# A change to a kernel

A Trainium2 kernel in Tile. Each change is traced through the code before it is run; then its result is given, and at the end why.

## The reference

~~~python
import jax, jax.numpy as jnp
from jax import lax
import numpy as np
D_MODEL = 1024
BATCH = 1
SEQ = 2048
DEPTH = 1
HEAD_DIM = 64
ATT_WIDTH = D_MODEL // 2
N_ATT_HEADS = ATT_WIDTH // HEAD_DIM
DIL_PATTERNS = ((128, 1), (512, 4), (2048, 16))
POOL_WIDTH = D_MODEL - ATT_WIDTH
POOL_WINDOWS = (2, 4, 8, 16)
N_POOL_GROUPS = len(POOL_WINDOWS)
POOL_GROUP_DIM = POOL_WIDTH // N_POOL_GROUPS
IN_WIDTH = 3 * ATT_WIDTH + POOL_WIDTH
MIX_WIDTH = ATT_WIDTH + POOL_WIDTH
D_FF = ((8 * D_MODEL // 3 + 127) // 128) * 128
CONV_WIDTH = 3
PLE_DIM = 256
EPS = 1e-6
kernel_name = "hybrid_dilated_attn_multiscale_pool_block"
def _rmsnorm(t, g):
    tf = t.astype(jnp.float32)
    inv = lax.rsqrt(jnp.mean(tf * tf, axis=-1, keepdims=True) + EPS)
    return (tf * inv * g.astype(jnp.float32)).astype(t.dtype)
def _alibi_slopes(n_heads):
    return jnp.exp2(-8.0 * (jnp.arange(n_heads, dtype=jnp.float32) + 1.0) / n_heads)
def _dilated_branch(q, k, v, slopes, window, dil):
    B, S, H, Dh = q.shape
    span = window // dil
    unit = span * dil
    Sp = -(-S // unit) * unit
    L = Sp // dil
    nb = L // span
    pad = ((0, 0), (0, Sp - S), (0, 0), (0, 0))
    def blocks(t):
        return jnp.pad(t, pad).reshape(B, nb, span, dil, H, Dh)
    def with_prev(t):
        prev = jnp.pad(t, ((0, 0), (1, 0), (0, 0), (0, 0), (0, 0), (0, 0)))[:, :nb]
        return jnp.concatenate([prev, t], axis=2)
    qb = blocks(q)
    kk = with_prev(blocks(k))
    vv = with_prev(blocks(v))
    s = jnp.einsum('bnqrhd,bnkrhd->bnrhqk', qb, kk,
                   preferred_element_type=jnp.float32)
    qi = jnp.arange(span)[:, None]
    kj = jnp.arange(2 * span)[None, :]
    diff = qi + span - kj
    blk = jnp.arange(nb)[:, None, None]
    valid = (diff >= 0) & (diff <= span) & (blk * span - span + kj[None] >= 0)
    dist = (diff * dil).astype(jnp.float32)
    s = s - slopes[:, None, None] * dist
    s = jnp.where(valid[:, None, None], s, -jnp.inf)
    m = jnp.max(s, axis=-1, keepdims=True)
    e = jnp.exp(s - m)
    den = jnp.sum(e, axis=-1)
    o = jnp.einsum('bnrhqk,bnkrhd->bnqrhd', e, vv.astype(jnp.float32))
    den_t = jnp.transpose(den, (0, 1, 4, 2, 3))
    m_t = jnp.transpose(m[..., 0], (0, 1, 4, 2, 3))
    o = o / den_t[..., None]
    o = o.reshape(B, Sp, H, Dh)[:, :S]
    return o, m_t.reshape(B, Sp, H)[:, :S], den_t.reshape(B, Sp, H)[:, :S]
def _dilated_attention(q, k, v, slopes):
    outs, maxes, dens = [], [], []
    for window, dil in DIL_PATTERNS:
        o, m, d = _dilated_branch(q, k, v, slopes, window, dil)
        outs.append(o)
        maxes.append(m)
        dens.append(d)
    o = jnp.stack(outs)
    m = jnp.stack(maxes)
    d = jnp.stack(dens)
    w = d * jnp.exp(m - jnp.max(m, axis=0, keepdims=True))
    w = w / jnp.sum(w, axis=0, keepdims=True)
    return jnp.sum(w[..., None] * o, axis=0)
def _multiscale_pool(u, pool_w, pool_scale):
    B, S, _ = u.shape
    ug = u.astype(jnp.float32).reshape(B, S, N_POOL_GROUPS, POOL_GROUP_DIM)
    cs0 = jnp.pad(jnp.cumsum(ug, axis=1), ((0, 0), (1, 0), (0, 0), (0, 0)))
    upper = cs0[:, 1:]
    t = jnp.arange(S)
    diffs = []
    for g, w in enumerate(POOL_WINDOWS):
        lower = jnp.pad(cs0[:, :, g], ((0, 0), (w - 1, 0), (0, 0)))[:, :S]
        count = jnp.minimum(t + 1, w).astype(jnp.float32)[None, :, None]
        diffs.append((upper[:, :, g] - lower) / count - ug[:, :, g])
    dlt = jnp.stack(diffs, axis=2).astype(u.dtype)
    y = jnp.einsum('bsgc,gce->bsge', dlt, pool_w)
    y = y * pool_scale.reshape(N_POOL_GROUPS, POOL_GROUP_DIM)
    return y.reshape(B, S, POOL_WIDTH)
def _shift(t, s):
    if s == 0:
        return t
    return jnp.pad(t, ((0, 0), (s, 0), (0, 0)))[:, :t.shape[1]]
def _causal_dwconv(t, w, b):
    y = b
    for kk in range(CONV_WIDTH):
        y = y + w[kk] * _shift(t, CONV_WIDTH - 1 - kk)
    return y
def setup_inputs(seed: int = 0) -> dict:
    key = jax.random.key(seed)
    ks = jax.random.split(key, 20)
    f32 = jnp.float32
    def nrm(k, shape, scale):
        return jax.random.normal(k, shape, f32) * scale
    return {
        "x": nrm(ks[0], (BATCH, SEQ, D_MODEL), 1.0),
        "p": nrm(ks[1], (DEPTH, BATCH, SEQ, PLE_DIM), 1.0),
        "ln_mix": 1.0 + nrm(ks[2], (DEPTH, D_MODEL), 0.02),
        "w_in": nrm(ks[3], (DEPTH, D_MODEL, IN_WIDTH), D_MODEL ** -0.5),
        "pool_w": nrm(ks[4], (DEPTH, N_POOL_GROUPS, POOL_GROUP_DIM, POOL_GROUP_DIM), POOL_GROUP_DIM ** -0.5),
        "pool_scale": 1.0 + nrm(ks[5], (DEPTH, POOL_WIDTH), 0.1),
        "w_out": nrm(ks[6], (DEPTH, MIX_WIDTH, D_MODEL), MIX_WIDTH ** -0.5),
        "ln_ffn": 1.0 + nrm(ks[7], (DEPTH, D_MODEL), 0.02),
        "w_up": nrm(ks[8], (DEPTH, D_MODEL, 2 * D_FF), D_MODEL ** -0.5),
        "conv_w": nrm(ks[9], (DEPTH, CONV_WIDTH, 2 * D_FF), CONV_WIDTH ** -0.5),
        "conv_b": nrm(ks[10], (DEPTH, 2 * D_FF), 0.02),
        "w_down": nrm(ks[11], (DEPTH, D_FF, D_MODEL), D_FF ** -0.5),
        "ln_ple": 1.0 + nrm(ks[12], (DEPTH, D_MODEL), 0.02),
        "w_ple_gate": nrm(ks[13], (DEPTH, D_MODEL, D_MODEL), D_MODEL ** -0.5),
        "w_ple": nrm(ks[14], (DEPTH, PLE_DIM, D_MODEL), PLE_DIM ** -0.5),
        "ln_final": 1.0 + nrm(ks[15], (D_MODEL,), 0.02),
    }
def reference(x, p, ln_mix, w_in, pool_w, pool_scale, w_out, ln_ffn, w_up, conv_w, conv_b,
              w_down, ln_ple, w_ple_gate, w_ple, ln_final):
    B, S, _ = x.shape
    slopes = _alibi_slopes(N_ATT_HEADS)
    h = x
    for i in range(DEPTH):
        hn = _rmsnorm(h, ln_mix[i])
        z = hn @ w_in[i]
        q = z[..., :ATT_WIDTH].reshape(B, S, N_ATT_HEADS, HEAD_DIM) * (HEAD_DIM ** -0.5)
        k = z[..., ATT_WIDTH:2 * ATT_WIDTH].reshape(B, S, N_ATT_HEADS, HEAD_DIM)
        v = z[..., 2 * ATT_WIDTH:3 * ATT_WIDTH].reshape(B, S, N_ATT_HEADS, HEAD_DIM)
        u = z[..., 3 * ATT_WIDTH:]
        att = _dilated_attention(q, k, v, slopes).reshape(B, S, ATT_WIDTH).astype(h.dtype)
        pool = _multiscale_pool(u, pool_w[i], pool_scale[i]).astype(h.dtype)
        h = h + jnp.concatenate([att, pool], axis=-1) @ w_out[i]
        hn = _rmsnorm(h, ln_ffn[i])
        up = _causal_dwconv(hn @ w_up[i], conv_w[i], conv_b[i])
        gate, val = jnp.split(up, 2, axis=-1)
        h = h + (jax.nn.silu(gate) * val) @ w_down[i]
        g = jax.nn.sigmoid(_rmsnorm(h, ln_ple[i]) @ w_ple_gate[i])
        h = h + g * (p[i] @ w_ple[i])
    return _rmsnorm(h, ln_final)
_drawn_inputs = setup_inputs
def setup_inputs(seed=0):
    import zlib
    import numpy as np
    out = dict(_drawn_inputs(seed))
    spreads = {}
    factors = {'ln_mix': 4.524, 'ln_ffn': 4.694, 'conv_b': 4.798, 'ln_ple': 8.0, 'ln_final': 2.861}
    for name, (base, spread) in spreads.items():
        noise = np.random.default_rng([zlib.crc32(name.encode()), seed]).standard_normal(out[name].shape)
        drawn = base * np.exp(spread * noise) if base else spread * noise
        out[name] = __import__('jax').numpy.asarray(drawn.astype(out[name].dtype))
    for name, factor in factors.items():
        out[name] = (out[name] * factor).astype(out[name].dtype)
    return out
~~~

## The kernel

This version passes the check below. Parts that the changes do not touch are left out, as marked.

~~~python
import itertools
import math
from contextlib import ExitStack
import concourse.bass as bass
import concourse.tile as tile
from concourse import mybir
from concourse.masks import make_identity
from concourse._compat import with_exitstack
F32 = mybir.dt.float32
F32R = mybir.dt.float32r
AF = mybir.ActivationFunctionType
ALU = mybir.AluOpType
PSUM = bass.MemoryType.PSUM
DRAM = bass.MemoryType.DRAM
P = 128
# ... lines 16 to 23 left out
CH = 512
# ... lines 25 to 44 left out
class Ticker:
    def __init__(self):
        self.todo = []
    def later(self, n, fn):
        self.todo.append([n, fn])
# ... lines 50 to 68 left out
def rms_scale(nc, g, st, acc, n=CH):
    nj = n // P
    accs = acc if isinstance(acc, list) else [acc]
    for j in range(nj):
        for i, a in enumerate(accs):
# ... lines 74 to 100 left out
def spread(nc, pool, g, bc, dgs, n=CH):
    nj = n // P
    for i, dg in enumerate(dgs):
# ... lines 104 to 136 left out
def phase_project(tc, g, xT, w_in, pool_w, rcnt):
    nc = tc.nc
    tk = g.ticker
    NZ, NV = 6, 3
    chunks = [(0, 256), (256, 256)] + [(t, CH) for t in range(CH, S, CH)]
    with ExitStack() as ctx:
# ... lines 143 to 166 left out
        def fetch(c, grp, k):
# ... lines 168 to 175 left out
            nc.sync.dma_start(raw, w_in[k * P : (k + 1) * P, grp * 512 : (grp + 1) * 512])
# ... lines 177 to 202 left out
                else:
                    xt = sb.tile([P, 4, CH], F32, tag="x", bufs=2, name=f"x{c}_{hf}")
                st.tiles.append(xt)
                m = 2 if c == 0 else 4
                for a in range(0, 4, m):
                    ka = slice(4 * hf + a, 4 * hf + a + m)
                    nc.sync.dma_start(xt[:, a : a + m, :n], xT[ka, :, t0 : t0 + n].rearrange("k p t -> p k t"))
                    if c == 0:
                        fetch_to(2 * hf + a // 2)
                st.xs += [xt[:, k, :] for k in range(4)]
            return st
        def square(st, k):
            if st.acc is None:
                st.acc = sb.tile([P, CH], F32, tag="acc", name="acc")
            eng = nc.gpsimd if st is first and k % 2 else None
            add_square(nc, sb, st.acc, st.xs[k][:, : st.n], k == 0, 1, zt if st is first else None, eng)
        def scale(st):
            st.pw = rms_scale(nc, g, psum1.tile([P, CH], F32, tag="st", name="st"), st.acc, st.n)
            st.dgs = spread_prep(nc, g, sb, st.pw, st.n)
        def spread_(st):
            st.inv = spread(nc, None, g, psum1.tile([P, CH], F32, tag="st", name="bc"), st.dgs, st.n)[:, : st.n]
        def norm_a(st, k):
            xk = st.xs[k][:, : st.n]
            if st.scaled:
                gain = g.vec[:, V_MIX + k : V_MIX + k + 1]
                nc.vector.scalar_tensor_tensor(xk, xk, gain, st.inv[:, : st.n], op0=ALU.mult, op1=ALU.mult)
            else:
                nc.vector.tensor_tensor(xk, xk, st.inv[:, : st.n], op=ALU.mult)
        def norm_b(st, k):
            hi = sb.tile([P, CH], F32R, tag="hnh", bufs=KD, name=f"hnh{k}")
            lo = sb.tile([P, CH], F32R, tag="hnl", bufs=KD, name=f"hnl{k}")
            n = st.n
            st.hn[k] = hi[:, :n], lo[:, :n]
            if st.scaled:
                nc.scalar.copy(hi, st.xs[k])
                st.low = lambda: nc.vector.tensor_tensor(lo, st.xs[k], fp(hi), op=ALU.subtract)
                return
            gain = g.vec[:, V_MIX + k : V_MIX + k + 1]
            nc.scalar.activation(hi[:, :n], st.xs[k][:, :n], AF.Copy, scale=gain)
            st.low = lambda: nc.vector.scalar_tensor_tensor(
                lo[:, :n], st.xs[k][:, :n], gain, fp(hi[:, :n]), op0=ALU.mult, op1=ALU.subtract
            )
        order = []
        for c, grps in enumerate(GROUPS):
            if c == 4:
                order += [(c, "x", m) for m in range(28)]
            order += [(c, grp, k) for grp in grps for k in range(KD)]
        wants = []
        for i, (c, grp, k) in enumerate(order):
            if grp == "x" and QUADS[k // HK][1][0] == "t":
                wants.append((i - 4 if k < 11 else i, c, grp, k))
            elif c == 0 or grp == 3:
                wants.append((i, c, grp, k))
        raws, fetched = {}, [0]
        def fetch_to(i):
            while fetched[0] < len(wants) and wants[fetched[0]][0] <= i:
                _, c, grp, k = wants[fetched[0]]
                raws[c, grp, k] = fetch(c, grp, k)
                fetched[0] += 1
        done = [0]
        def ahead(i):
            while done[0] < len(wants) and wants[done[0]][0] <= i:
                w, c, grp, k = wants[done[0]]
                done[0] += 1
                fetch_to(w)
                raw = raws.pop((c, grp, k))
                if grp == "x":
                    held[grp, k] = load_w(sb, raw, grp, k, "wu", 3, nc.gpsimd if QUADS[k // HK][1] == "t3" else nc.vector)
                    continue
                low = ACFG["low"][min(c, 2)][grp][k % 2]
                low = nc.vector if low else nc.gpsimd
                if grp < 3:
                    held[grp, k] = load_w(wres, raw, grp, k, f"w{grp}", HK if grp == 1 else KD, low)
                else:
                    held[grp, k] = load_w(sb, raw, grp, k, "wu", 3, low)
            fetch_to(i + ACFG["ld"] if i < 8 * 3 - ACFG["ld"] - ACFG["la"] - 1 else i + ACFG["lu"])
        sums = []
        def quad_sums(q):
            b = []
            def load():
# ... lines 283 to 289 stand in the diff
                o, x, y = ((b11, b12, b11), (b12, b22, b12), (b22, b22, b11), (b21, b21, b22))[n]
                nc.vector.tensor_tensor(o, x, y, op=ALU.subtract)
# ... lines 292 to 298 stand in the diff
            for n in range(4):
                sums[i0 * KD + step0 + n] = parts[1 + n]
        def emit_q(row, j, src):
            hi, lo = zpair("q", CH)
            nc.scalar.activation(hi, src, AF.Copy, scale=QSCALE)
            nc.vector.scalar_tensor_tensor(lo, src, QSCALE, fp(hi), op0=ALU.mult, op1=ALU.subtract)
            cs = slice(row * CH, (row + 1) * CH)
            rdma(nc, g.qh[j][:, cs], hi)
            rdma(nc, g.ql[j][:, cs], lo)
        def emit_k(row, j, src):
            hi, lo = (by_residue(z) for z in zpair("k", CH))
            pr = src.rearrange("p (j r) -> p r j", r=4)
            nc.scalar.copy(hi, pr)
            nc.vector.tensor_tensor(lo, pr, fp(hi), op=ALU.subtract)
            rdma(nc, residues(g.kk[j][:, 0], row * CH, CH), hi)
            rdma(nc, residues(g.kk[j][:, 1], row * CH, CH), lo)
        def pair(old, new):
            n = nbank[0]
            ta, tb = (n + 1, n + 2, "st", n - 3), (n - 2, n - 1, n, "py")
            A = [by_tag(t, "za") for t in ta]
            B = None
            rs, ops, temps = {}, {}, {}
            a11, a12, a21, a22 = old.xs[:HK], old.xs[HK:], new.xs[:HK], new.xs[HK:]
            s1 = [sb.tile([P, 15 + CH], F32, tag="u", bufs=3, name="s1")[:, :CH] for _ in range(3)]
            s1.append(sb.tile([P, CH], F32, tag="sq", bufs=1, name="s1"))
            quads = {"s1": s1, "s3": a11, "s4": a12, "s2": temps}
            def room(x):
                if x == 0:
                    two = [fp(sb.tile([P, H, 2, DH], F32R, tag="vt", bufs=NV, name="r").rearrange("p h a d -> p (h a d)")) for _ in range(2)]
                    return [two[j // 2][:, (j % 2) * CH : (j % 2 + 1) * CH] for j in range(4)]
                t = new.tiles[x - 2]
                return [t[:, j, :] for j in range(4)]
            def kept(j, x, src):
                if j == 0:
                    rs[x] = room(x)
                nc.scalar.copy(rs[x][j], src)
            def whole(j, x, src, emit, row):
                r = rs[x][j]
                nc.vector.tensor_tensor(r, r, src, op=ALU.add)
                emit(row, j, r)
            def normed_(k):
                norm_b(new, k)
                new.low()
            def sum_2(q):
                nc.vector.tensor_tensor(s1[q], a21[q], a22[q], op=ALU.add)
                t = temps[q] = sb.tile([P, 15 + CH], F32, tag=("sa", "sb")[q % 2], name="t")[:, :CH]
                nc.vector.tensor_tensor(t, s1[q], a11[q], op=ALU.subtract)
                nc.vector.tensor_tensor(a12[q], a12[q], t, op=ALU.subtract)
            def operand(m):
                x, q = divmod(m, HK)
                ah, al = (sb.tile([P, CH], F32R, tag="a" + z, bufs=3, name="a" + z) for z in "hl")
                split(nc, ah, al, quads[QUADS[x][0]][q], nc.vector)
                ops[m] = ah, al
            for m in range(28):
                x, q = divmod(m, HK)
                pa, wb, chain, starts = QUADS[x]
                ahead(step[0] + ACFG["la"])
                step[0] += 1
                if x == 1 and q == 0:
                    tk.flush()
                if not chain and starts and q == 0:
                    B = [by_tag(t, "zb") for t in tb]
                bank = A if chain else B
                if wb[0] == "t":
                    wh, wl = held.pop(("x", m))
                else:
                    wh, wl = held[int(wb[2]) - 1, q + HK * (wb[1] == "2")]
                if pa[0] == "a":
                    ah, al = (old if pa[1] == "1" else new).hn[q + HK * (pa[2] == "2")]
                else:
                    ah, al = ops.pop(m)
                for j in range(4):
                    js = slice(j * P, (j + 1) * P)
                    mm3(nc, bank[j], wh[:, js], wl[:, js], ah, al, starts and q == 0, q == HK - 1, not starts)
                tk.tick()
                if 2 <= m < 2 + HK:
                    sum_2(m - 2)
                    if m < 5:
                        operand(m + 6)
                if 4 <= m < 4 + HK:
# ... lines 379 to 386 stand in the diff
                        if x in (0, 2, 3):
                            f = lambda j=j, x=x, src=src: kept(j, x, src)
                        elif x == 6:
                            f = lambda j=j, src=src: emit_k(2, j, src)
                        else:
                            of, emit, row = {1: (0, emit_q, 2), 4: (3, emit_k, 3), 5: (2, emit_q, 3)}[x]
                            f = lambda j=j, src=src, of=of, emit=emit, row=row: whole(j, of, src, emit, row)
# ... lines 394 to 400 stand in the diff
            if k < 2:
                ahead(k)
            norm_b(cur, k)
            cur.low()
        step = [0]
        for c, (t0, n) in enumerate(chunks):
            cs = slice(t0, t0 + n)
            final = c == len(chunks) - 1
            if final:
                tags = pair(old, cur)
            nxt = last_ if c == 3 else None
# ... lines 412 to 418 stand in the diff
                else:
                    ps = [ring(f"z{c}_{grp}_{j}") for j in range(nt)]
                apart = final and grp == 2
                for k in range(KD if not apart else 0):
                    if gi == 0 and c == 0 and k < KD - ACFG["nk"]:
                        norm_b(cur, k + ACFG["nk"])
                        cur.low()
                    ahead(step[0] + ACFG["la"])
                    if step[0] in sums:
                        sums[step[0]]()
                    step[0] += 1
                    wh, wl = held[grp, k]
                    ah, al = cur.hn[k]
                    for j in range(nt):
                        js = slice(j * P, (j + 1) * P)
                        if grp == 2:
                            mm3(nc, ps[j], ah[:, js], al[:, js], wh, wl, k == 0, k == KD - 1)
                        else:
                            mm3(nc, ps[j][:, :n], wh[:, js], wl[:, js], ah, al, k == 0, k == KD - 1)
                    tk.tick()
                    if gi == 0 and k == (6 if c < 2 else 4) and c < 3:
                        nxt = loads(c + 1)
                    if c == 2 and gi == 0 and k == 6:
                        last_ = loads(4)
                    if gi == 1 and c < 2:
                        square(nxt, k)
                    if c == 2 and gi == 1:
                        if k < 4:
                            square(nxt, 2 * k)
                            square(nxt, 2 * k + 1)
                        if k == 5:
                            scale(nxt)
                        if k == 7:
                            spread_(nxt)
                    if c == 2 and gi == 2:
                        norm_a(nxt, k)
                        square(last_, k)
                    if c == 2 and gi == 3:
                        if k > 0:
                            nxt.low()
                        norm_b(nxt, k)
# ... lines 460 to 472 stand in the diff
                        norm_a(nxt, k)
                        if k > 0:
                            norm_b(nxt, k - 1)
                    if gi == 0 and c == 0:
                        if k < 4:
                            square(cur, 2 * k)
                            square(cur, 2 * k + 1)
                        if k == ACFG["sc"]:
                            scale(cur)
                        if k == KD - 1:
                            spread_(cur)
                            inv = nxt.xs[0][:, n : 2 * n]
                            nc.scalar.copy(inv, cur.inv)
                    if gi == 0 and 0 < c < 3 and k < 2:
                        cur.low()
                        if k == 0:
                            norm_b(cur, KD - 1)
                    if c == 0 and gi == 0 and k == 4:
                        raw = small("pw_raw")
                        nc.sync.dma_start(raw.rearrange("p (a b) -> p a b", a=4), pool_w)
                        split(nc, pw_h.rearrange("p a b -> p (a b)"), pw_l.rearrange("p a b -> p (a b)"), raw)
                        nc.sync.dma_start(rc, rcnt)
                unscaled = list(range(nt)) if c == 0 and grp != 2 else []
                def by_inv():
                    if unscaled:
                        pu = ps[unscaled.pop(0)][:, :n]
                        nc.vector.tensor_tensor(pu, pu, inv, op=ALU.mult)
                by_inv()
                for j in range(nt):
                    if apart:
                        for k in range(KD):
                            js = slice(j * P, (j + 1) * P)
                            ah, al = cur.hn[k]
                            mm3(nc, ps[j], ah[:, js], al[:, js], *held[grp, k], k == 0, k == KD - 1)
                            if k % 4 == 3:
                                tk.tick()
                    by_inv()
                    pj = ps[j][:, :n]
                    pr = pj.rearrange("p (j r) -> p r j", r=4)
                    if grp == 0:
                        hi, lo = zpair("q", n)
                        nc.scalar.activation(hi, pj, AF.Copy, scale=QSCALE)
                        nc.vector.scalar_tensor_tensor(lo, pj, QSCALE, fp(hi), op0=ALU.mult, op1=ALU.subtract)
                        rdma(nc, g.qh[j][:, cs], hi)
                        rdma(nc, g.ql[j][:, cs], lo)
                    elif grp == 1:
                        hi, lo = (by_residue(z) for z in zpair("k", n))
                        nc.scalar.copy(hi, pr)
                        nc.vector.tensor_tensor(lo, pr, fp(hi), op=ALU.subtract)
                        rdma(nc, residues(g.kk[j][:, 0], t0, n), hi)
                        rdma(nc, residues(g.kk[j][:, 1], t0, n), lo)
                    elif grp == 2:
                        vt = sb.tile([P, H, 2, DH], F32R, tag="vt", bufs=NV, name="vt")
                        pv = ps[j].rearrange("p (h d) -> p h d", h=H)
                        if c == 0:
                            sc = cur.pw[:, j : j + 1]
                            nc.scalar.activation(vt[:, :, 0, :], pv, AF.Copy, scale=sc)
                            nc.vector.scalar_tensor_tensor(
                                vt[:, :, 1, :], pv, sc, fp(vt[:, :, 0, :]), op0=ALU.mult, op1=ALU.subtract
                            )
                        else:
# ... lines 534 to 540 stand in the diff
                        pool_branch(nc, g, sb, psum1, c, j, pj, t0, n, tails[j], rc, pw_h, pw_l, zpair, final)
            old, cur = cur, nxt
        tk.flush()
def by_residue(t):
    return t.rearrange("p (r j) -> p r j", r=4)
def residues(t, t0, n):
    c, j0 = t0 // CH, t0 % CH // 4
    return t[:, c, :, j0 : j0 + n // 4]
def pool_branch(nc, g, sb, psum, c, q, ps, t0, n, tail, rc, pw_h, pw_l, zpair, final):
    HALO = 15
    w = WINDOWS[q]
    cs = slice(t0, t0 + n)
    u = sb.tile([P, HALO + CH], F32, tag="u", bufs=3, name="u")
    if c == 0:
        nc.gpsimd.memset(u[:, :HALO], 0.0)
    else:
        nc.gpsimd.tensor_copy(u[:, :HALO], tail)
    nc.scalar.copy(u[:, HALO : HALO + n], ps)
    if not final:
        nc.gpsimd.tensor_copy(tail, u[:, n : n + HALO])
    def means():
        cur, first, have, i = u, 0, 1, 0
        while have < w:
            nxt = sb.tile([P, HALO + CH], F32, tag=("sa", "sb")[i % 2], name="ws")
            first += have
            eng = nc.gpsimd if q in ACFG["pq"] and n == CH and have in ACFG["ph"] else nc.vector
            eng.tensor_tensor(
                nxt[:, first : HALO + n], cur[:, first : HALO + n], cur[:, first - have : HALO + n - have], op=ALU.add
            )
            cur, have, i = nxt, have * 2, i + 1
        dl = cur[:, HALO : HALO + n]
        uu = u[:, HALO : HALO + n]
        if c == 0:
            nc.vector.tensor_tensor(dl[:, :16], dl[:, :16], rc[:, q, :], op=ALU.mult)
            nc.vector.tensor_tensor(dl[:, :16], dl[:, :16], uu[:, :16], op=ALU.subtract)
            nc.vector.scalar_tensor_tensor(dl[:, 16:], dl[:, 16:], 1.0 / w, uu[:, 16:], op0=ALU.mult, op1=ALU.subtract)
        else:
            nc.vector.scalar_tensor_tensor(dl, dl, 1.0 / w, uu, op0=ALU.mult, op1=ALU.subtract)
        dh, dlo = zpair("d", n)
        nc.scalar.copy(dh, dl)
        def rest():
            nc.vector.tensor_tensor(dlo, dl, fp(dh), op=ALU.subtract)
            g.ticker.later(1 if final else ACFG["fi"], lambda: finish(dh, dlo))
        if final:
            rest()
        else:
            g.ticker.later(1, rest)
    def finish(dh, dlo):
        py = psum.tile([P, CH], F32, tag="py", name="py")[:, :n]
        mm3(nc, py, pw_h[:, q, :], pw_l[:, q, :], dh, dlo, True, True)
        sc = g.vec[:, V_PS + q : V_PS + q + 1]
        hi, lo = zpair("m", n)
        def emit():
            nc.scalar.activation(hi, py, AF.Copy, scale=sc)
            nc.vector.scalar_tensor_tensor(lo, py, sc, fp(hi), op0=ALU.mult, op1=ALU.subtract)
            nc.gpsimd.dma_start(fp(g.mh[4 + q][:, cs]), fp(hi))
            nc.gpsimd.dma_start(fp(g.ml[4 + q][:, cs]), fp(lo))
        g.ticker.later(1, emit)
    g.ticker.later(ACFG["ml"][1 if t0 >= CH else 0][q], means)
def tokens(t, n):
    return t[:, n // 4, :, 32 * (n % 4) : 32 * (n % 4) + 32]
def two_tiles(t, n):
    c, m = divmod(n, 4)
    if m:
        return t[:, c, :, 32 * m - 32 : 32 * m + 32].rearrange("p r (b j) -> p b r j", b=2)
    flat = t.rearrange("p c r j -> p (c r j)")
    a = (c - 1) * CH + 96
    return flat[:, a : a + 2 * 416].rearrange("p (b s j) -> p b s j", b=2, j=32)[:, :, 0:13:4, :]
def phase_attention(tc, g, mx, near_b, far_b):
    nc = tc.nc
    NS = H * NQ
    LAST = 4 * H - 2
    with ExitStack() as ctx:
        sb = ctx.enter_context(tc.tile_pool(name="b_sb", bufs=1, reuse_waits="tile"))
        ps_n = ctx.enter_context(tc.tile_pool(name="b_n", bufs=1, space=PSUM, reuse_waits="tile"))
        ps_f = ctx.enter_context(tc.tile_pool(name="b_f", bufs=2, space=PSUM, reuse_waits="tile"))
        ps_t = ctx.enter_context(tc.tile_pool(name="b_t", bufs=1, space=PSUM, reuse_waits="tile"))
        ps_o = ctx.enter_context(tc.tile_pool(name="b_o", bufs=2, space=PSUM, reuse_waits="tile"))
        heads, steps, groups, pairs = {}, {}, {}, {}
        def load_qk(h):
# ... lines 621 to 646 left out
        V_STEPS = {n: (("v3", "v1")[x], q) for x in range(2) for q, n in enumerate(((24, 28, 32, 36), (30, 34, 38, 42))[x])}
# ... lines 648 to 762 left out
        def copy_out(copy, gi, near):
# ... lines 764 to 768 left out
            sums.later(3, lambda: nc.gpsimd.tensor_tensor(dst[mine], dst[mine], t[mine], op=ALU.add))
# ... lines 770 to 809 left out
        def mix(s):
            for pr in range(NPAIR - 1):
# ... lines 812 to 820 left out
                for c in range(NCH):
                    quick = pr == NPAIR - 2
                    at = d - (12 + 4 * c if quick else 13 + 7 * c)
                    if at == 0:
                        mix_fetch(nc, g, mx, nc.sync, pr, pairs[pr], c)
                    if at == 6:
# ... lines 827 to 940 left out
def last_fetch(nc, ps, pt, c):
    sel = pt.sel[:, c].rearrange("p e d -> p (e d)")
    for x in range(2):
        for i, w in enumerate(pt.w[x]):
# ... lines 945 to 1012 left out
def phase_rest(tc, g, mxs, mx, last_pair, xT, pT, w_out, w_up, w_down, w_gate, w_ple, outT):
    nc = tc.nc
    tk = g.ticker
    NW = 5
    with ExitStack() as ctx:
# ... lines 1018 to 1123 left out
        def split_w(i, *names):
            if i >= len(turns):
                return
            if names[1:]:
# ... lines 1128 to 1130 left out
                for x, nm in enumerate(names):
# ... lines 1132 to 1222 left out
        def out_norm(c, acc):
# ... lines 1224 to 1227 left out
            tk.later(4, one)
        for c in range(NCH):
# ... lines 1230 to 1247 left out
            def part(grp, kk):
                for k in kk:
# ... lines 1250 to 1252 left out
                    tk.tick()
# ... lines 1254 to 1318 left out
            else:
# ... lines 1320 to 1325 left out
                for grp in range(2):
                    begin(grp)
                    if grp and early:
                        for q, names in enumerate(early):
# ... lines 1330 to 1352 left out
        def product(pst, p, i, w, first):
            wh, wl = W.pop((i, w))
            for k in range(HK):
                ksl = slice(k * P, (k + 1) * P)
                ah, al = A[p][k]
                for n, (x, y) in enumerate(((wh, ah), (wh, al), (wl, ah))):
# ... lines 1359 to 1361 left out
            tk.tick()
# ... lines 1363 to 1456 left out
        def down_sums(q):
# ... lines 1458 to 1463 left out
            def rest():
                b11, b12, b21, b22 = b
                for n, (o, x, y) in enumerate(((b11, b12, b11), (b12, b22, b12), (b22, b22, b11), (b21, b21, b22))):
# ... lines 1467 to 1469 left out
        with tc.manual_schedule(engines=set(EN.values())):
# ... lines 1471 to 1479 left out
            for i in range(len(turns) + 1):
# ... lines 1481 to 1503 left out
                def splits(slot):
                    if i == 0:
                        at = {4: (("b11", "t2"),), 5: (("t1", "t3"),), 6: (("b22", "b21"), ("t4",))}
                    else:
                        at = {2: (("b11", "t2"),), 4: (("t1", "t3"),), 6: (("b22", "b21"), ("t4",))}
                    for names in at.get(slot, ()):
# ... lines 1510 to 1641 left out
        for n, (half, x, q) in enumerate(order):
# ... lines 1643 to 1675 left out
            tk.tick()
# ... lines 1677 to 1693 left out
        tk.later(6, fin)
# ... lines 1695 to 1714 left out
        def norm3(i):
# ... lines 1716 to 1725 left out
            tk.later(2, rest)
        for i, (t0, n, off, row) in enumerate(pieces):
# ... lines 1728 to 1764 left out
            if i == 0:
                for grp in range(2):
                    gps = [bank("gp") for _ in range(4)]
                    for k in range(KD):
                        for j in range(4):
                            gate(k, 4 * grp + j, gps[j])
                        if k % 2:
                            tk.tick()
# ... lines 1773 to 1780 left out
            else:
                for j in range(KD):
# ... lines 1783 to 1787 left out
                    tk.tick()
# ... lines 1789 to 1791 left out
            def one(n=n, acc=acc, hs=hs, cs=cs, sqs=sqs, whole=whole):
                dgs = spread_prep(nc, g, sb, rms_scale(nc, g, bank2("st"), [acc] + sqs, n), n)
                tk.later(1, lambda: two_(n, dgs, hs, cs, whole))
            def two_(n, dgs, hs, cs, whole):
# ... lines 1796 to 1805 left out
                for j in range(KD):
                    tk.later(j // 2, lambda j=j: scaled(j))
            tk.later(1 if last else 2, one)
        tk.flush()
@with_exitstack
def tile_layer(ctx, tc, xT, pT, vec, w_in, pool_w, w_out, w_up, w_down, w_gate, w_ple, near_b, far_b, rcnt, outT, upto=9):
# ... lines 1812 to 1851 left out
    with tc.manual_schedule(engines={mybir.EngineType.PE}):
        with tc.manual_schedule(engines={EN[e] for e in ACFG["man"]}):
            phase_project(tc, g, xT, w_in, pool_w, rcnt)
# ... lines 1855 to 1863 left out
_INS = ["xT", "pT", "vec", "w_in", "pool_w", "w_out", "w_up", "w_down", "w_gate", "w_ple", "near_b", "far_b", "rcnt"]
def _layout(i):
# ... lines 1866 to 1887 left out
    return {
# ... lines 1889 to 1895 left out
        "w_in": c(np.asarray(i["w_in"])[0]),
# ... lines 1897 to 1922 left out
~~~

## The check

Each version is built for the chip and then run in the instruction-level simulator with its race detector on. The run must end, and the outputs must be finite and agree with the reference within bounds. A version can fail by a data race, a semaphore race, a deadlock, NaN or inf, wrong values, a read of memory that it has not written, or a refusal by the build. The simulator fills memory that was never written with NaN and refuses most reads of bytes that still belong to an earlier tile. Tile gives a tile its slot at its first write; tiles of one tag take their slots in the order in which the code first writes them, while other ready work may be reordered; a deadlock over slots is found when the kernel is built. The race detector takes semaphore waits and drains, with what follows from them, as order. Queue order serves between TensorE's matmuls and transposes, except in the row-tile case below; on another engine it does not order a compute instruction's write after an earlier compute instruction's read, whatever the distance. It also counts as data races, when nothing orders them, two engines on one PSUM bank and 32-partition quadrant, reads included; two matmuls from different row tiles of one tiling mode into one bank and quadrant; and two Pool instructions in which different Q7 cores both read or both write the same 16 partitions, the cores being counted from each operand's start partition. A wait on an engine's compute instruction covers its earlier compute instructions. Most reads of SBUF or PSUM bytes last written under another tensor's name are refused, padding included.

## Change 1, to the kernel above

~~~diff
--- before.py
+++ after.py
@@ -283,7 +283,7 @@
                 for k in (q, q + HK):
                     for x in range(2):
                         t = fp(sb.tile([P, CH], F32R, tag="ah" if x else "al", bufs=3, name="b"))
-                        nc.sync.dma_start(t, w_in[k * P : (k + 1) * P, x * CH : (x + 1) * CH])
+                        nc.gpsimd.dma_start(t, w_in[k * P : (k + 1) * P, x * CH : (x + 1) * CH])
                         b.append(t)
             def subtract(n):
                 b11, b12, b21, b22 = b
@@ -292,7 +292,7 @@
                 nc.gpsimd.dma_start(g.qd[q][("t1", "t3", "t2", "t4")[n]], o)
             return [load] + [lambda n=n: subtract(n) for n in range(4)]
         sums = {}
-        for q, (at, step0) in enumerate((((2, 1), 0), ((2, 2), 2), ((3, 0), 0), ((3, 1), 0))):
+        for q, (at, step0) in enumerate((((2, 0), 2), ((2, 1), 1), ((2, 2), 3), ((3, 0), 3))):
             parts = quad_sums(q)
             i0 = sum(len(x) for x in GROUPS[: at[0]]) + at[1]
             sums[i0 * KD + step0 - 4] = parts[0]
@@ -379,8 +379,8 @@
                     nc.vector.tensor_tensor(a11[m - 4], a11[m - 4], a21[m - 4], op=ALU.subtract)
                 if 8 <= m < 17 or 21 <= m < 25:
                     operand(m + 3)
-                if 8 <= m < 16:
-                    normed_(m - 8)
+                if 10 <= m < 18:
+                    normed_(m - 10)
                 if q == HK - 1:
                     for j in range(4):
                         src = bank[j]
@@ -394,7 +394,7 @@
                         if x == 6 and j == 0:
                             f()
                         else:
-                            tk.later(max(1, j if x == 6 else 1 + j), f)
+                            tk.later(max(1, j) if x == 6 else 1 + j // 2 if x in (1, 4, 5) else 1 + j, f)
             return [(n - 2, n - 1, n, n + 1), (n + 2, "st", n - 3, n - 2)]
         cur = first = loads(0)
         for k in range(ACFG["nk"]):
@@ -412,7 +412,7 @@
             for gi, grp in enumerate(GROUPS[c]):
                 if gi == 2 and c < 2:
                     tk.later(2, lambda st=nxt: scale(st))
-                    tk.later(5, lambda st=nxt: spread_(st))
+                    tk.later(7, lambda st=nxt: spread_(st))
                 nt = 4 if grp != 2 else n // P
                 if final:
                     ps = [by_tag(t, f"z{c}_{grp}_{j}") for j, t in enumerate(tags[gi])]
@@ -460,13 +460,12 @@
                     if c == 3 and gi == 0 and k == 0:
                         cur.low()
                     if c == 3 and gi == 0:
-                        if k == 1:
+                        if k == 3:
                             scale(nxt)
-                        if k == 3:
+                        if k == 7:
                             spread_(nxt)
-                        if k > 3:
-                            norm_a(nxt, 2 * k - 8)
-                            norm_a(nxt, 2 * k - 7)
+                    if c == 3 and gi == 1:
+                        norm_a(nxt, k // 2 + 4 * (k % 2))
                     if gi == 3 and c < 2:
                         if k > 1:
                             nxt.low()
@@ -534,7 +533,7 @@
                             nc.scalar.copy(vt[:, :, 0, :], pv)
                             nc.vector.tensor_tensor(vt[:, :, 1, :], pv, fp(vt[:, :, 0, :]), op=ALU.subtract)
                         for dst in (g.vn[t0 // P + j], g.vf[:, t0 // P + j]):
-                            (nc.gpsimd if final else nc.sync).dma_start(
+                            (nc.gpsimd if final or c < 2 else nc.sync).dma_start(
                                 fp(dst.rearrange("r j h a d -> j r (h a d)")), fp(vt.rearrange("p h a d -> p (h a d)"))
                             )
                     else:
~~~

### Trace

1. The diff, in order.
- Hunk 1: the quad loads of `w_in` into tags "ah"/"al" (bufs=3) move from the sync queue to the gpsimd queue.
- Hunk 2: new positions for the entries of the dict `sums`, which is keyed by step number.
- Hunk 3: `normed_` in `pair` runs at m = 10..17 instead of 8..15 (tags "hnh"/"hnl").
- Hunk 4: the delay of `whole` becomes `1 + j // 2` for x in (1, 4, 5).
- Hunk 5: `spread_` is delayed 7 ticks instead of 5 (PSUM tag "st").
- Hunk 6: in c == 3, `scale` moves to k == 3, `spread_` to k == 7, and `norm_a` to group gi == 1.
- Hunk 7: the v stores of c < 2 go through gpsimd.

2. Hunk 1: is a plain load legal on gpsimd? Source and destination are both 4-byte. The destination is wrapped in `fp(...)`, which is how float32r tiles are viewed elsewhere, and the sync queue, which cannot cast, took the same pair. The destination is SBUF and the shape stays [128, 512]. The Trainium skill says DMAs issued from any engine run on the same 16 engines, and that order between DMAs comes from completion semaphores. Tile generates those from tile accesses, whichever queue issues. Legal.

3. Hunk 2, the keys. `sums[i0 * KD + step0 - 4] = parts[0]` places the load. `sums[i0 * KD + step0 + n] = parts[1 + n]`, for n = 0..3, places the four subtractions. KD is 1024/128 = 8. `i0` counts the groups before chunk `at[0]`, plus `at[1]`. GROUPS is not printed, but `gi == 3 and c < 2` and `c == 2 and gi == 3` show at least four groups in chunks 0 to 2. Let X be the step number at the start of chunk 2 (64 if chunks 0 and 1 have four groups each).

4. The old positions by hand.
- q=0 at (2,1),0: load X+4, subtractions X+8..X+11.
- q=1 at (2,2),2: load X+14, subtractions X+18..X+21.
- q=2 at (3,0),0, with four groups in chunk 2: load X+28, subtractions X+32..X+35.
- q=3 at (3,1),0: load X+36, subtractions X+40..X+43.

All keys are distinct.

5. The new positions.
- q=0 at (2,0),2: load X-2, subtractions X+2, X+3, X+4, X+5.
- q=1 at (2,1),1: load X+8+1-4 = X+5, subtractions X+9..X+12.
- q=2 at (2,2),3: load X+16+3-4 = X+15, subtractions X+19..X+22.
- q=3 at (3,0),3: load X+31, subtractions X+35..X+38.

Key X+5 occurs twice. Does anything chain the two functions? The store is a plain dict assignment. The loop runs q=0 first, so `sums[X+5]` holds `subtract(3)` of q=0 until q=1 replaces it with its own `load`. The consumer is `if step[0] in sums: sums[step[0]]()`, one call per step. Thus `subtract(3)` of q=0 is never called. The result does not depend on X, because both entries lie relative to chunk 2.

6. What is lost? With n = 3, `(b21, b21, b22)` gives o = b21, and `nc.gpsimd.dma_start(g.qd[q][("t1", "t3", "t2", "t4")[n]], o)` writes name "t4". So the "t4" block of `g.qd[0]` is not written by this phase. No other printed line writes `g.qd`.

7. Is it read? `pair` runs 28 steps, seven products of HK = 4 slices each. `operand` is called for products m = 8..10 (m+6), 11..19 and 24..27 (m+3). So x = 0, 1 and 5 take normalised tiles directly, and x = 5 takes the new chunk's. The four differences in `subtract` are those of the seven-product scheme, where the remaining direct product multiplies by t4. For an "x" entry whose `QUADS[...][1]` starts with "t", `wants` gains an entry and `fetch` brings the block in; `held[grp, k] = load_w(...)` then splits it. The body of `fetch` for "x" and the table QUADS are left out. `wb[0] == "t"` and the four names stored point to `g.qd` as the source. The slice q=0 of t4 is therefore fetched from DRAM that nothing wrote.

8. Is there an earlier slot problem on "ah"/"al"? The q=0 loads take two of three slots of each tag. The q=1 loads take the third, then the slot of q=0's b21 (al) and b12 (ah). q=0's tiles end with their loads or with `subtract(0)`..`subtract(2)` at X+2..X+4 and their DMAs, all earlier in the code than X+5. There is no cycle.

9. Hunk 3: does `room` overwrite `new.xs` before `normed_` reads it? x = 2 finishes at m = 11. `kept` for j = 0..3 then fires at the ticks of m = 12..15 and writes `new.tiles[0][:, j]`, while `normed_(0..3)` runs at m = 10..13. x = 3 finishes at m = 15, and its copies fire at ticks 16..19 against `normed_(4..7)` at 14..17. Each read comes first in the code. The last `normed_` at 17 precedes x = 5, which starts at m = 20. The order holds.

10. Hunk 4: for x = 4 (ends m = 19), `whole` fires at ticks 20, 20, 21, 21 and reads `rs[3]`, filled at ticks 16..19. x = 1 reads `rs[0]`, whose copies from m = 3 are forced out by `tk.flush()` at m = 4. Filled in time.

11. Hunk 5: group gi == 2 ticks eight times over k, and seven ticks fall inside it, so `st.inv` exists before gi == 3. Hunk 6: `k // 2 + 4 * (k % 2)` gives 0, 4, 1, 5, 2, 6, 3, 7, each once. `spread_` at k == 7 of gi == 0 precedes gi == 1, and `pair` takes "st" only later in the code. Hunk 7 changes only the queue of a plain store.

12. Forecast: the duplicate key X+5 drops one subtraction with certainty, on every schedule. The "t4" block for q=0 is then fetched from DRAM that was never written. A refusal of that read is expected first; if it were let through, the NaN fill would reach x = 5 and the q rows of the last chunk. The version is expected to fail by reading unwritten memory.

Verdict before the run: it reads memory that it has not written, or goes out of bounds (chance of passing: 3 in 100).

### Result

The version produced NaN or inf.

~~~text
NonfiniteError: qd0t4_406 has 65536 nan elements, 100%
~~~

## Trying a fix

Step 5 found it: key X+5 held two functions. The message's `qd0t4_406` is the lost "t4" block of `g.qd[0]`; 65536 is 128*512, the whole block. A repair can give them distinct keys. Moving q=1 one step later delays only its own work and leaves the other positions alone.

~~~diff
--- before.py
+++ after.py
@@ -293,5 +293,5 @@
             return [load] + [lambda n=n: subtract(n) for n in range(4)]
         sums = {}
-        for q, (at, step0) in enumerate((((2, 0), 2), ((2, 1), 1), ((2, 2), 3), ((3, 0), 3))):
+        for q, (at, step0) in enumerate((((2, 0), 2), ((2, 1), 2), ((2, 2), 3), ((3, 0), 3))):
             parts = quad_sums(q)
             i0 = sum(len(x) for x in GROUPS[: at[0]]) + at[1]
~~~

The keys for q=1 become X+6 and X+10 to X+13, clear of X+5 before them and X+15 after them, so all twenty functions run and `qd0t4_406` is written. Each load still follows the preceding quad's last subtraction, which keeps the three slots of "ah" and "al" in turn. The remaining risk is a fault hidden by the early stop, perhaps in the moved `spread_`, `norm_a` or store queues; none shows in the printed lines. Chance of passing: 85 in 100.

The patched version passed the check.

The pass confirms that separate keys cure the fault and that no other hunk fails this check with the change complete; no hunk was run alone, so none is proven by itself. The patched version was not run on a chip. The patch only moves q=1's load and subtractions one step later than the change had them, still ahead of their old places, and every hunk stays. The printed positions show no other repeat to mend.

## Why change 1 failed

The rule comes from the code: `sums` is a dict and holds one function per step number, so a second assignment to a step removes the first without a message. Before the change, every load and subtraction had a step of its own.

A chip would be harmed too (not run): the program lacks the store, so a later reader of the block would get whatever DRAM held.

The trace in hindsight. The cause was reached, but the expected form of failure was not the one reported. Step 5 decided it: `Key X+5 occurs twice`; the pass of the patched version bears it out.

Step 12, after `A refusal of that read is expected first`, named the wrong form of failure (reading unwritten memory): the run reported `NonfiniteError`, for NaN in the unwritten block itself; it does not show NaN reaching x = 5, which that step named as the second branch.

Step 7 rested on the left-out `fetch` body and `QUADS` for the reader of t4, and step 12's x = 5 rests on the same unseen table. The message settles that the block of q=0 is NaN throughout, not which product uses it. Step 3 leaned on unprinted GROUPS, harmlessly, since X cancels for the two colliding entries.

The patched version showed no second fault.

To carry over. When a change moves entries of a schedule kept as a dict by step number, list every key of every entry, loads included, and look for repeats: a later assignment silently deletes earlier work.
